# A change to a kernel

A Trainium2 kernel in raw Bass. Each change is traced through the code before it is run; then its result is given, and at the end why.

## The inputs

From the reference program:

~~~python
D_MODEL = 1024
BATCH = 1
SEQ = 2048
DEPTH = 1
DEC_BATCH = 8
DEC_SEQ = 8
PAST_LEN = 16384
PAGE_SIZE = 128
N_MEM = 256
MIX_WIDTH = 2 * D_MODEL
ML_WIDTH = D_MODEL
ML_HEADS = 4
ML_HEAD_DIM = ML_WIDTH // ML_HEADS
CONV_CH = D_MODEL // 2
CONV_K = 3
XA_WIDTH = D_MODEL // 2
XA_HEADS = 4
XA_HEAD_DIM = XA_WIDTH // XA_HEADS
CHUNK = 64
EPS = 1e-6
IN_SIZES = [ML_WIDTH] * 5 + [ML_HEADS, ML_HEADS] + [CONV_CH] * 4 + [XA_WIDTH] * 2
IN_COLS = sum(IN_SIZES)
kernel_name = "hybrid_mlstm_shortconv_memxattn_step"
_drawn_inputs = setup_inputs
def setup_inputs(seed: int = 0) -> dict:
    key = jax.random.key(seed)
    ks = jax.random.split(key, 20)
    nrm = jax.random.normal
    f32 = jnp.float32
    x_prompt = nrm(ks[0], (BATCH, SEQ, D_MODEL), f32)
    x_sample = nrm(ks[1], (DEC_BATCH, DEC_SEQ, D_MODEL), f32)
    state_mlstm_C = 0.05 * nrm(ks[2], (DEPTH, DEC_BATCH, ML_HEADS, ML_HEAD_DIM, ML_HEAD_DIM), f32)
    state_mlstm_n = 0.5 * nrm(ks[3], (DEPTH, DEC_BATCH, ML_HEADS, ML_HEAD_DIM), f32)
    state_mlstm_m = jax.random.uniform(ks[4], (DEPTH, DEC_BATCH, ML_HEADS), f32, 0.0, 4.0)
    state_conv = 0.5 * nrm(ks[5], (DEPTH, DEC_BATCH, CONV_K - 1, CONV_CH), f32)
    cache_mem_k = nrm(ks[6], (DEPTH, DEC_BATCH, N_MEM, XA_HEADS, XA_HEAD_DIM), f32)
    cache_mem_v = nrm(ks[7], (DEPTH, DEC_BATCH, N_MEM, XA_HEADS, XA_HEAD_DIM), f32)
    mem_prompt = nrm(ks[8], (BATCH, N_MEM, D_MODEL), f32)
    g_norm = 1.0 + 0.05 * nrm(ks[9], (DEPTH, D_MODEL), f32)
    w_in = nrm(ks[10], (DEPTH, D_MODEL, IN_COLS), f32) * D_MODEL ** -0.5
    forget_bias = jnp.tile(jnp.linspace(3.0, 6.0, ML_HEADS, dtype=f32), (DEPTH, 1))
    b_if = jnp.concatenate([0.1 * nrm(ks[11], (DEPTH, ML_HEADS), f32),
                            forget_bias + 0.1 * nrm(ks[12], (DEPTH, ML_HEADS), f32)], axis=-1)
    g_head = 1.0 + 0.05 * nrm(ks[13], (DEPTH, ML_WIDTH), f32)
    conv_w = nrm(ks[14], (DEPTH, CONV_K, CONV_CH), f32) * CONV_K ** -0.5
    conv_b = 0.02 * nrm(ks[15], (DEPTH, CONV_CH), f32)
    g_mem = 1.0 + 0.05 * nrm(ks[16], (DEPTH, D_MODEL), f32)
    w_mem_kv = nrm(ks[17], (DEPTH, D_MODEL, 2 * XA_WIDTH), f32) * D_MODEL ** -0.5
    w_out = nrm(ks[18], (DEPTH, MIX_WIDTH, D_MODEL), f32) * MIX_WIDTH ** -0.5
    g_final = 1.0 + 0.05 * nrm(ks[19], (D_MODEL,), f32)
    return {"x_prompt": x_prompt, "x_sample": x_sample,
            "state_mlstm_C": state_mlstm_C, "state_mlstm_n": state_mlstm_n,
            "state_mlstm_m": state_mlstm_m, "state_conv": state_conv,
            "cache_mem_k": cache_mem_k, "cache_mem_v": cache_mem_v,
            "mem_prompt": mem_prompt,
            "g_norm": g_norm, "w_in": w_in, "b_if": b_if, "g_head": g_head,
            "conv_w": conv_w, "conv_b": conv_b, "g_mem": g_mem, "w_mem_kv": w_mem_kv,
            "w_out": w_out, "g_final": g_final}
def setup_inputs(seed=0):
    import zlib
    import numpy as np
    out = dict(_drawn_inputs(seed))
    spreads = {}
    factors = {'g_head': 2.912, 'conv_b': 8.0, 'cache_mem_k': 3.737, 'cache_mem_v': 2.917}
    for name, (base, spread) in spreads.items():
        noise = np.random.default_rng([zlib.crc32(name.encode()), seed]).standard_normal(out[name].shape)
        drawn = base * np.exp(spread * noise) if base else spread * noise
        out[name] = __import__('jax').numpy.asarray(drawn.astype(out[name].dtype))
    for name, factor in factors.items():
        out[name] = (out[name] * factor).astype(out[name].dtype)
    return out
~~~

## The kernel

This version passes the check below. Parts that the changes do not touch are left out, as marked.

~~~python
from contextlib import ExitStack
import concourse.bass as bass
from concourse import mybir
F32 = mybir.dt.float32
F32R = mybir.dt.float32r
ALU = mybir.AluOpType
ACT = mybir.ActivationFunctionType
AX = mybir.AxisListType
P = 128
D = 1024
KD = D // P
T = 2048
DB, DT = 8, 8
# ... lines 14 to 41 left out
def wait(eng, sem, value):
    if isinstance(value, int) and value <= 0:
        return
    eng.wait_ge(sem, value)
def layer(nc, x_prompt, x_sample, st_C, st_n, st_m, st_conv, mem_k, mem_v, mem_prompt,
          g_norm, w_in, b_if, g_head, conv_w, conv_b, g_mem, w_mem_kv, w_out, g_final,
# ... lines 48 to 50 left out
    with ctx:
        S = Semaphores(nc)
# ... lines 53 to 55 left out
        def sb(c, name, shape, dt=F32, side="left"):
            return c.enter_context(nc.sbuf_tensor(name, shape, dt, side=side))
        w = dict(
            qk=dram("scr_qk", (16, P, TT)), xa=dram("scr_xa", (8, P, TT)), vo=dram("scr_vo", (16, P, TT)), z=dram("scr_z", (8, P, TT)),
            yc=dram("scr_yc", (4, P, TT)), acc=dram("scr_acc", (TT, D)),
            gate=dram("scr_gate", (16, TT)), negr=dram("scr_negr", (H, TT)),
            a=dram("scr_a", (H, TT)), g=dram("scr_g", (H, TT)), ws=dram("scr_ws", (H, TT)),
            em=dram("scr_em", (H, TT)), last=dram("scr_last", (2, H * NT)), mprev=dram("scr_mprev", (H * NT,)),
            mkT=dram("scr_mkT", (P, H, NM)),
            wc=dram("scr_wc", (H * NT + H * DB,)))
        bank = [ctx.enter_context(nc.psum_tensor(f"bank{i}", [P, 512], F32)) for i in range(8)]
        ident = sb(ctx, "ident", [P, P])
        columns = gate_columns(lambda *a: sb(ctx, *a))
        raw = sb(ctx, "raw", [P, KD, 512])
        work = sb(ctx, "work", [P, 2120])
        with ExitStack() as c:
            xf = sb(c, "xf", [P, 7, 4, HALF])
        with ExitStack() as c:
            wide = sb(c, "m_wide", [P, 8 * D])
        convw = sb(ctx, "convw", [P, 2, 4, D], F32R)
        late = nc.alloc_semaphore("late_stored")
        acc_late = nc.alloc_semaphore("last_sums_stored")
        with ExitStack() as c01:
            wstage = sb(c01, "wstage", [P, D])
# ... lines 80 to 87 stand in the diff
                project(nc, S, lambda *a: sb(c, *a), bank, ident, w, xf, convw, wstage, xh, xl, rows, gm, junk, raw, work, columns, late, x_prompt,
                        x_sample, g_norm, mem_prompt, g_mem, w_mem_kv, mk_prompt, mv_prompt, w_in, w_out, b_if, g_head, conv_w, conv_b, st_conv, st_m, conv_prompt, conv_sample,
                        m_prompt, m_sample)
        S.phase_done()
        area = sb(ctx, "area", [P, AREA])
        nT = sb(ctx, "nT", [P, 2, DB * H])
        mask, smask = sb(ctx, "mask", [P, P]), sb(ctx, "smask", [P, 4 * DT])
        with ExitStack() as c:
            kv = sb(c, "s_kv", [P, 16, D])
        wmh, wml = sb(ctx, "wm_h", [P, KM, D], F32R), sb(ctx, "wm_l", [P, KM, D], F32R)
        with ExitStack() as c:
            attend(nc, S, lambda *a: sb(c, *a), bank, w, ident, raw, work, convw, late, acc_late, area, nT, mask, smask, kv, wmh, wml, work[:, 2112:2120],
                   mem_k, mem_v, mv_prompt, w_out, x_prompt, x_sample, st_n)
        S.phase_done()
        with ExitStack() as c:
            recur(nc, S, lambda *a: sb(c, *a), bank, w, ident, raw, work, wide, acc_late, area, nT, mask, smask, columns, wmh,
                  wml, g_final, st_C, C_prompt, n_prompt, C_sample, n_sample, y_prompt, y_sample)
# ... lines 105 to 115 left out
HALF = 352
PASS = 2 * HALF
PASSES = TT // PASS
ROW_TILES = [[(PASS * s + max(0, P * i - 64 * (s == 1)), 64 if i == (5, 0, 5)[s] else P) for i in range(6)]
             for s in range(PASSES)]
PRODUCTS = ("A11 B11", "S1 T1", "S2 T2", "A12 B21", "S3 T3", "S4 B22", "A22 T4")
A11, S1, S2, A12, S3, S4, A22 = range(7)
HOME = {(0, 0): A11, (0, 1): A12, (1, 0): S3, (1, 1): A22}
def pieces(s, tile):
    a, n = ROW_TILES[s][tile]
    at = a - PASS * s
    out = []
    for half in range(2):
        lo, hi = max(at, HALF * half), min(at + n, HALF * (half + 1))
        if lo < hi:
            out.append((half, lo - HALF * half, hi - lo, lo - at))
    return out
def x_rows(x_prompt, x_sample, s, tile):
# ... lines 134 to 139 stand in the diff
         ("o", 3), ("qx", 0), ("qx", 1)]
PAIRS = [job for job in ORDER if job[0] != "gate"]
UNITS_A_PASS = len(ORDER)
JOBS = [(s, kind, i) for s in range(PASSES) for kind, i in ORDER]
FIRST_COLUMN = {"qk": COL_QK, "v": COL_TM, "o": COL_TM + D, "z": COL_TM + 2 * D, "qx": COL_XA, "zx": COL_XA + 512}
LOADS, SQUARES, NORMS, BACKS, SUMS = 3, 4, 5, 6, 27
EVERY = 4
def raw_pairs(raw):
    return raw.ap().rearrange("p k n -> p (k n)").rearrange("p (r k n) -> p r k n", r=2, k=KD)
def pair_weights(w_in, kind, i):
    rows = w_in[0].rearrange("(k p) n -> p k n", p=P)
    if kind in ("u", "cv"):
        first, second = {"u": (1, 2), "cv": (0, 3)}[kind]
        return [(slice(P * j, P * (j + 1)), rows[:, :, COL_CV + a * CC + P * i:COL_CV + a * CC + P * (i + 1)])
                for j, a in enumerate((first, second))]
    at = FIRST_COLUMN[kind] + 2 * P * i
    return [(slice(0, 2 * P), rows[:, :, at:at + 2 * P])]
# ... lines 157 to 164 left out
class Counts:
    def __init__(self):
        blocks = pairs = convs = 0
# ... lines 168 to 171 left out
        for s, kind, i in JOBS:
# ... lines 173 to 175 left out
            self.block.append(blocks)
            self.free.append(list(last))
            for b in range(n):
                last[b] = blocks + b + 1
            blocks += n
# ... lines 181 to 205 left out
def project(nc, S, sb, bank, ident, w, xf, convw, wstage, xh, xl, rows, gmem, junk, raw, work, columns, late, x_prompt,
            x_sample, g_norm, mem_prompt, g_mem, w_mem_kv, mk_prompt, mv_prompt, w_in, w_out, b_if,
            g_head, conv_w, conv_b, st_conv, st_m, conv_prompt, conv_sample, m_prompt, m_sample):
    wch, wcl = convw[:, 0], convw[:, 1]
    wraw = raw_pairs(raw)
    wt = sb("wt", [P, 3, 4, P])
    wh, wl = sb("wh", [P, 7, 4, P], F32R), sb("wl", [P, 7, 4, P], F32R)
    snap = sb("snap", [P, 4, HALF])
    stage = sb("stage", [P, 2, 2, PASS])
    xin = sb("xin2", [P, D])
    gx = sb("gx2", [P, D])
    wkv = (*(stage[:, 0].rearrange("p a n -> p (a n)")[:, 0:D], stage[:, 1].rearrange("p a n -> p (a n)")[:, 0:D]),
           snap.ap().rearrange("p a n -> p (a n)")[:, 0:D])
    memT = work[:, 0:KD * NM].rearrange("p (k s) -> p k s", k=KD)
    kvs = work[:, 0:2048].rearrange("p (i n) -> p i n", i=4)
    mkT = xin[:, :].rearrange("p (h s) -> p h s", h=H)
    ss1, sd1, rs1 = (sb(n, [P, NR]) for n in ("ss1", "sd1", "rs1"))
    eps = sb("eps", [P, 1])
# ... lines 224 to 227 left out
    graw = sb("graw", [P, KD, 8])
# ... lines 229 to 255 left out
    def row_count(u):
        return P if u < 2 else ROW_TILES[0][u - 2][1]
    def moved(u):
        return sum(1 if x < 2 else len(pieces(0, x - 2)) for x in range(u + 1))
    def backs(u, kh):
        src = bank[2 * (u % 2) + kh].ap().rearrange("p (k n) -> p k n", k=4)
        if u < 2:
            return [(memT[:, 4 * kh:4 * kh + 4, u * P:(u + 1) * P], src)]
        return [(xf[:, HOME[half, kh], :, to:to + n], src[:, :, at:at + n]) for half, to, n, at in pieces(0, u - 2)]
    def place(q):
        return q % UNITS_A_PASS
    def source(q, b):
# ... lines 268 to 270 left out
        r = wraw[:, CN.pair[q] % 2]
# ... lines 272 to 278 left out
    def blocks(q):
        return 0 if q >= N else 3 if JOBS[q][1] == "gate" else 7
# ... lines 281 to 284 left out
        return at // EVERY if s < PASSES - 1 and at >= 0 and at % EVERY == 0 and at // EVERY < 6 else None
    def dest(q, n):
        s, kind, i = JOBS[q]
        c = slice(PASS * s, PASS * (s + 1))
        to, at = {"qk": (w["qk"], 2 * i), "v": (w["vo"], 2 * i), "o": (w["vo"], 8 + 2 * i), "z": (w["z"], 2 * i),
                  "qx": (w["xa"], 2 * i), "zx": (w["xa"], 4 + 2 * i), "cv": (w["yc"], i)}[kind]
        return to[at + n, :, c]
    def outputs(q):
        p = CN.pair[q] % 2
        return [[stage[:, p, n, HALF * half:HALF * (half + 1)] for half in range(2)] for n in range(2)]
    def before_write(eng, q, n):
        r = CN.pair[q]
        p = r % 2
        wait(eng, S[f"stored{p}{n}"], CN.stored[q][n])
        wait(eng, S["post"], CN.posted[q - 1][0] if q else 0)
    def turned_before(s, i):
        return sum(len(pieces(x + 1, j)) for x in range(s + 1) for j in range(6) if (x, j) < (s, i))
# ... lines 302 to 327 stand in the diff
        sp.wait_ge(S["bif_zero"], 1)
        sp.dma_start(bif[0:8, :], b_if[0].rearrange("(a b) -> a b", b=1)).then_inc(S["bif_loaded"], 16)
        def load(q):
            if q >= N or JOBS[q][1] == "gate":
                return
            r = CN.pair[q]
            if r >= 2:
                old = [x for x in range(q) if JOBS[x][1] != "gate" and CN.pair[x] == r - 2][0]
                sp.wait_ge(S["w_low"], CN.block[old] + 7)
            for cols, src in pair_weights(w_in, *JOBS[q][1:]):
                sp.dma_start(wraw[:, r % 2, :, cols], src).then_inc(S[f"raw_loaded{r % 2}"], 16)
        def store(q):
            if q < 0 or JOBS[q][1] == "gate":
                return
            kind, p = JOBS[q][1], CN.pair[q] % 2
            for n in stored_rows(kind)[::-1]:
                if kind in ("z", "zx"):
# ... lines 345 to 422 left out
        def next_stage(q):
            if q == N - 2:
                sp.wait_ge(S["post"], CN.posts)
                sources = (w["mkT"], w["xa"][0:H, :, 0:P].rearrange("f p t -> p f t"), w["yc"][:, :, 0:P].rearrange("f p t -> p f t"))
                for (a, b), src in zip(WORK_PARTS, sources):
                    sp.dma_start(work[:, a:b].rearrange("p (h t) -> p h t", h=4), src).then_inc(S["out_w_loaded"], 16)
            if q >= N - 2:
                p = CN.pair[q] % 2
                sp.wait_ge(S["w_low"], CN.block[q] + 7)
# ... lines 432 to 456 left out
    def _(pool):
        pool.memset(eps[:, :], EPS).then_inc(S["eps_ready"], 1)
        pool.memset(ident[:, :], 0.0).then_inc(S["ident_zero"], 1)
        pool.wait_ge(S["ident_zero"], 1)
        pool.affine_select(out=ident[:, :], in_=ident[:, :], compare_op=ALU.not_equal, fill=1.0, base=0,
# ... lines 462 to 464 left out
        def combine(q):
# ... lines 466 to 470 left out
            x = wraw[:, r % 2]
            b11, b12, b21, b22 = x[:, 0:4, 0:P], x[:, 0:4, P:2 * P], x[:, 4:8, 0:P], x[:, 4:8, P:2 * P]
            wait(pool, S["w_low"], old + 2 if r else 0)
            pool.tensor_tensor(wt[:, 0], b12, b11, ALU.subtract).then_inc(S["t_ready"], 1)
            pool.wait_ge(S["t_ready"], 4 * r + 1)
            wait(pool, S["w_low"], old + 3 if r else 0)
# ... lines 477 to 479 left out
            wait(pool, S["w_low"], old + 7 if r else 0)
# ... lines 481 to 489 left out
        def rstd(q):
# ... lines 491 to 503 left out
            sync(pool.tensor_scalar(ms[:, c], ms[:, c], 1.0 / D, EPS, ALU.mult, ALU.add))
# ... lines 505 to 527 left out
    def _(pe):
        def product(q, b, out, first):
            pe.wait_ge(S["w_low"], CN.block[q] + b + 1)
# ... lines 531 to 537 left out
        def gates(q):
# ... lines 539 to 541 left out
            for b, parts in ((0, ((6, A11), (7, S1))), (1, ((6, A12),)), (2, ((7, A22),))):
                pe.wait_ge(S["w_low"], CN.block[q] + b + 1)
                for where, x in parts:
                    for k in range(4):
                        pe.matmul(bank[where][:, 0:HALF], wh[:, b, k, :], xh[:, x, k, :], start=(b == 0 and k == 0), stop=False)
                        m = pe.matmul(bank[where][:, 0:HALF], wh[:, b, k, :], xl[:, x, k, :], start=False,
                                      stop=(b > 0 and k == 3))
                m.then_inc(S["product"], 1)
        def turn(q):
# ... lines 551 to 556 left out
            for k in range(KD):
                m = pe.transpose(bank[6 + k // 4][:, (k % 4) * P:(k % 4) * P + n], xin[:n, k * P:(k + 1) * P], ident[:n, :n])
            m.then_inc(S["x_turned2"], 1)
        def turn_columns(q):
# ... lines 561 to 566 left out
            for n, tile in enumerate((gi, gw, gt)):
                m = pe.transpose(bank[6][:, n * R96:(n + 1) * R96], tile[:, :], ident[:R96, :R96])
            for j in range(4):
                for n, tile in enumerate((gi, gw, gt)):
                    m = pe.matmul(bank[7][32 * j:32 * j + DT, 8 * n:8 * n + 8], tile[:, 0:DT],
                                  ident[:R96, H * NT:R96].rearrange("p (h i j) -> p j i h", h=H, i=2)[:, j], start=True,
                                  stop=True, skip_group_check=True)
            m.then_inc(S["columns_turned"], 1)
        def turn_small(q):
# ... lines 576 to 579 left out
            pe.transpose(bank[7][:, 0:88], srow, ident[:88, :88]).then_inc(S["small_turned"], 1)
        def turn_states(q):
# ... lines 582 to 585 left out
            pe.transpose(bank[7][0:72, 0:P], cnew.ap().rearrange("p s w j -> p (s w j)"), ident[:, :]).then_inc(S["states_turned"], 1)
        pe.wait_ge(S["ident_ready"], 1)
        done = [0]
        def key_values(steps):
            for m in range(done[0], done[0] + steps):
                k, st = m // 2, m % 2
                pe.wait_ge(S[f"wkv_loaded{k % 3}"], 16 * (k // 3 + 1))
                for kv in range(2):
                    last = pe.matmul(bank[4 + 2 * st + kv][:, :], memT[:, k, st * P:(st + 1) * P],
                                     wkv[k % 3][:, kv * 512:(kv + 1) * 512], start=(k == 0), stop=(k == KD - 1))
                if st:
                    last.then_inc(S["wkv_used"], 1)
            done[0] += steps
        for u in range(NR):
            n, p = row_count(u), u % 2
            pe.wait_ge(S["rows_normed"], u + 1)
            if u >= 2:
                pe.wait_ge(S["back0"], moved(u - 2))
# ... lines 604 to 610 stand in the diff
                pe.wait_ge(S["back1"], 2)
            if u:
                key_values(1)
        key_values(2 * KD - NR + 1)
        def turn_mem_keys():
            pe.wait_ge(S["kv_copied"], 4)
            for st in range(2):
                for h in range(H):
                    m = pe.transpose(bank[4 + st][:, h * P:(h + 1) * P], kvs[:, 2 * st, h * P:(h + 1) * P], ident[:, :])
                m.then_inc(S["key_turned"], 1)
        for q in range(N):
            if JOBS[q][1] == "gate":
                if q == 1:
                    turn_mem_keys()
                gates(q)
                continue
            if q == 2:
                pe.wait_ge(S["mkT_ready"], 2)
            r = CN.pair[q]
            b, g, h = (bank[3 * (r % 2) + x][:, 0:HALF] for x in range(3))
            wait(pe, S["snap"], 4 * (r - 1))
            product(q, 0, b, True)
            wait(pe, S["out_dve"], 3 * (r - 2) + 2 if r >= 2 else 0)
            product(q, 1, g, True)
            pe.wait_ge(S["snap"], 4 * r + 1)
            product(q, 2, b, False)
            wait(pe, S["out_dve"], 3 * (r - 1))
            product(q, 3, h, True)
            pe.wait_ge(S["snap"], 4 * r + 3)
            product(q, 4, b, False)
            product(q, 5, g, False)
            pe.wait_ge(S["out_dve"], 3 * r + 1)
            product(q, 6, h, True)
            turn(q)
            turn_small(q)
            turn_states(q)
            turn_columns(q)
    @block.scalar
    def _(act):
        def w_high(q, b):
            if b >= blocks(q):
                return
            if JOBS[q][1] == "gate":
                act.wait_ge(S["gd_ready"], 1)
            elif b in (0, 3, 5):
                act.wait_ge(S[f"raw_loaded{CN.pair[q] % 2}"], CN.loaded[q])
            else:
                act.wait_ge(S["t_ready"], made(q, b))
            wait(act, S["product"], CN.free[q][b])
            act.activation(halves(q, b)[0], source(q, b), ACT.Copy).then_inc(S["w_high"], 1)
        def x_high(q, b):
            if first_of_pass(q):
                s = q // UNITS_A_PASS
                if b == 0:
                    act.wait_ge(S["s_made"], 4 * s)
                act.wait_ge(S["product"], CN.block[q - 1] + b + 1)
                act.activation(xh[:, b], xf[:, b], ACT.Copy).then_inc(S["x_high"], 1)
        def evacuate(q, i):
            s, kind, _ = JOBS[q]
            if kind == "gate":
                if i == 2:
# ... lines 672 to 677 left out
                    for half in range(2):
                        act.activation(gst[:, HALF * half:HALF * (half + 1)], bank[6 + half][0:16, 0:HALF], ACT.Identity,
# ... lines 680 to 684 left out
            b, g = (bank[3 * (r % 2) + x][:, 0:HALF] for x in range(2))
            if i in (0, 1, 2, 4):
# ... lines 687 to 692 left out
                act.activation(snap[:, n, :], g if n == 1 else b, ACT.Copy).then_inc(S["snap"], 1)
# ... lines 694 to 718 left out
        def gate_chain(q):
# ... lines 720 to 730 left out
            if at == 24:
                act.wait_ge(S["columns_turned"], 1)
                for n, name in enumerate(("gc", "wsc", "emc")):
                    act.activation(columns[name][:, :, :], bank[6][:, n * R96:n * R96 + H * NT].rearrange("p (h c) -> p h c", h=H),
                                   ACT.Copy).then_inc(S["columns_made"], 1)
                act.wait_ge(S["gate_set"], 7)
                for j in range(4):
                    rows = slice(32 * j, 32 * j + DT)
                    act.activation(columns["sg"][rows], bank[7][rows, 0:24].rearrange("p (n i h) -> p n i h", n=3, i=2),
                                   ACT.Copy).then_inc(S["columns_made"], 1)
        def small_back(q):
            if q == 3:
                act.wait_ge(S["small_turned"], 1)
                act.activation(small[:, :], bank[7][:, 0:88], ACT.Copy).then_inc(S["small_ready"], 1)
                act.activation(work[:, 2112:2120], bank[7][:, 0:8], ACT.Copy).then_inc(S["small_ready"], 1)
            if q == G + 19:
                act.wait_ge(S["states_turned"], 1)
                act.activation(crow, bank[7][0:72, 0:P], ACT.Copy).then_inc(S["crow_ready"], 1)
        def conv_weight(q):
            at = q - G - 4
            if at >= 0 and at % 6 == 0 and at // 6 < 4:
                k = at // 6
                act.wait_ge(S["wstage_loaded"], 16 * (k + 1))
                act.activation(wch[:, k, :], wstage[:, :], ACT.Copy).then_inc(S["wc_high"], 1)
        def squares(q):
# ... lines 756 to 761 left out
            act.wait_ge(S["x_loaded"], 16 * (6 * s + i + 1))
            wait(act, S["x_rstd"], 6 * s + i)
            done = turned_before(s, i)
            wait(act, S["x_back0"], done)
            wait(act, S["x_back1"], done)
            for half in range(2):
                act.activation(bank[6 + half][:n, :], xin[:n, 512 * half:512 * (half + 1)], ACT.Square,
                               accum_out=ss[:n, i, half:half + 1]).then_inc(S["x_squared"], 1)
        def back(q):
            i = turned_tile(q, BACKS)
            if i is None:
                return
            s = q // UNITS_A_PASS
            act.wait_ge(S["x_turned2"], 6 * s + i + 1)
            wait(act, S["x_high"], 7 * (s + 1) if s else 0)
            wait(act, S["x_low"], 7 * (s + 1))
            src = bank[6].ap().rearrange("p (k n) -> p k n", k=4)
            for half, to, n, at in pieces(s + 1, i):
# ... lines 780 to 788 stand in the diff
            act.wait_ge(S["x_turned"], u + 1)
            for dst, src in backs(u, 0):
                act.activation(dst, src, ACT.Copy).then_inc(S["back0"], 1)
        def first_high(b):
            if b in (S1, S2, S3, S4):
                act.wait_ge(S["s_ready"], {S1: 1, S2: 2, S3: 3, S4: 4}[b])
            else:
                act.wait_ge(S["back0"], moved(NR - 1))
# ... lines 797 to 802 stand in the diff
                rows_back(u - 1)
        rows_back(NR - 1)
        for b in range(3):
# ... lines 806 to 818 stand in the diff
                    st, kv = n // 2, n % 2
                    dst = (mk_prompt, mv_prompt)[kv][0, 0].rearrange("s h d -> s (h d)")[st * P:(st + 1) * P, :]
                    act.dma_start(dst, kvs[:, n, :]).then_inc(S["kv_stored"], 16)
            if q == 1 and i == 0:
                for st in range(2):
                    act.wait_ge(S["key_turned"], st + 1)
                    act.activation(mkT[:, :, st * P:(st + 1) * P], bank[4 + st].ap().rearrange("p (h s) -> p h s", h=H),
                                   ACT.Copy).then_inc(S["mkT_ready"], 1)
                act.wait_ge(S["mkT_ready"], 2)
                act.dma_start(w["mkT"], mkT).then_inc(S["kv_stored"], 16)
        for q in range(N):
            for i in range(7):
                evacuate(q, i)
                memory_out(q, i)
                post(q - 1, i)
                w_high(q + 1, i)
                x_high(q + 1, i)
                if i == 3:
                    small_back(q)
                    squares(q)
                    back(q)
                if i == 5:
                    conv_weight(q)
            gate_chain(q)
        for i in range(3):
            post(N - 1, i)
        act.wait_ge(S["columns_made"], 7)
    @block.vector
    def _(dve):
        ch = Chain(dve, S["p_step"])
        dve.memset(bif[:, :], 0.0).then_inc(S["bif_zero"], 1)
        def w_low(q, b):
            if b >= blocks(q):
                return
            dve.wait_ge(S["w_high"], CN.block[q] + b + 1)
            high, _, low = halves(q, b)
            dve.tensor_tensor(low, source(q, b), high.bitcast(F32), ALU.subtract).then_inc(S["w_low"], 1)
        def x_low(q, b):
            if first_of_pass(q):
                s = q // UNITS_A_PASS
                dve.wait_ge(S["x_high"], 7 * s + b + 1)
                dve.tensor_tensor(xl[:, b], xf[:, b], xh[:, b].bitcast(F32), ALU.subtract).then_inc(S["x_low"], 1)
        def evacuate(q, i):
            if JOBS[q][1] == "gate" or i not in (3, 5, 6):
                return
            r = CN.pair[q]
            g, h = (bank[3 * (r % 2) + x][:, 0:HALF] for x in (1, 2))
            (c11, c21), (c12, c22) = outputs(q)
            out, src, add, n = {3: (c11, h, 0, 0), 5: (c12, g, 2, 1), 6: (c21, h, 3, 0)}[i]
            dve.wait_ge(S["product"], CN.block[q] + i + 1)
            dve.wait_ge(S["snap"], 4 * r + add + 1)
            before_write(dve, q, n)
            dve.tensor_tensor(out, src, snap[:, add, :], ALU.add).then_inc(S["out_dve"], 1)
# ... lines 872 to 1002 left out
        def norm(q):
# ... lines 1004 to 1011 left out
            dve.scalar_tensor_tensor(xin[:n, :], xin[:n, :], rs[:n, i:i + 1], gx[:n, :], ALU.mult,
                                     ALU.mult).then_inc(S["x_normed"], 1)
        def back(q):
            i = turned_tile(q, BACKS)
            if i is None:
                return
            s = q // UNITS_A_PASS
            dve.wait_ge(S["x_turned2"], 6 * s + i + 1)
            src = bank[7].ap().rearrange("p (k n) -> p k n", k=4)
            for half, to, n, at in pieces(s + 1, i):
                dve.tensor_copy(xf[:, HOME[half, 1], :, to:to + n], src[:, :, at:at + n]).then_inc(S["x_back1"], 1)
        for tile, value in ((gi, MASKED), (gf, 0.0), (gz, 0.0), (gi2, 0.0), (gf2, 0.0)):
            dve.memset(tile[:, :], value).then_inc(S["gate_set"], 1)
        dve.memset(columns["sg"][:, 0:2], 0.0).then_inc(S["gate_set"], 1)
        dve.memset(columns["sg"][:, 2:3], 1.0).then_inc(S["gate_set"], 1)
        def norm_rows(u):
            n, c = row_count(u), slice(u, u + 1)
            dve.wait_ge(S["std_ready"], u + 1)
            dve.reciprocal(rs1[:n, c], sd1[:n, c]).then_inc(S["rstd_ready"], 1)
# ... lines 1031 to 1037 stand in the diff
            for dst, src in backs(u, 1):
                dve.tensor_copy(dst, src).then_inc(S["back1"], 1)
        def first_low(b):
            dve.wait_ge(S["x_high"], b + 1)
            dve.tensor_tensor(xl[:, b], xf[:, b], xh[:, b].bitcast(F32), ALU.subtract).then_inc(S["x_low"], 1)
        def combine_rows(b):
            at = (S1, S2, S3, S4).index(b)
            if at:
                dve.wait_ge(S["s_ready"], at)
            else:
                dve.wait_ge(S["back0"], moved(NR - 1))
                dve.wait_ge(S["back1"], moved(NR - 1))
# ... lines 1050 to 1057 stand in the diff
        first_low(0)
        combine_rows(S2)
        first_low(1)
        first_low(2)
        for b in range(3):
            w_low(0, b)
        first_low(3)
        w_low(0, 3)
        combine_rows(S3)
        first_low(4)
        w_low(0, 4)
        combine_rows(S4)
        first_low(5)
        w_low(0, 5)
        first_low(6)
        w_low(0, 6)
        dve.wait_ge(S["graw_loaded"], 16)
        dve.tensor_tensor(gd[:, :, :], graw[:, 4:8, :], graw[:, 0:4, :], ALU.subtract).then_inc(S["gd_ready"], 1)
        for q in range(N):
            for i in range(7):
                evacuate(q, i)
                post(q - 1, i)
                gate_chain(q, i)
                if i == 0:
                    conv_weight(q)
                if i == 3:
                    back(q)
                if i == 4:
                    norm(q)
                w_low(q + 1, i)
                x_low(q + 1, i)
        for i in range(7):
            post(N - 1, i)
    ctx.close()
TILES = NT + 1
SAMPLE_JOBS = {7: 0, 11: 1}
AREA = 8200
def tile_slots(area):
    br = [area[:, at:at + 1024].rearrange("p (a h t) -> p a h t", a=2, h=H) for at in (0, 4096)]
    vo = area[:, 1024:3072].rearrange("p (f t) -> p f t", f=16)
    z = area[:, 3072:4096].rearrange("p (f t) -> p f t", f=8)
    v1 = [area[:, at:at + 1028].rearrange("p (h e) -> p h e", h=H) for at in (5120, 6148)]
    return br, vo, z, v1, area[:, 7176:8200]
def load_gates(sp, w, br, t, sem):
    c = slice(t * P, (t + 1) * P)
    sp.dma_start(br[t % 2][:, 0, :, :], w["negr"][:, c].partition_broadcast(P)).then_inc(sem, 16)
    sp.dma_start(br[t % 2][:, 1, :, :], w["a"][:, c].partition_broadcast(P)).then_inc(sem, 16)
def load_rows(sp, w, name, tile, t, sem):
    sp.dma_start(tile, w[name][:, :, t * P:(t + 1) * P].rearrange("f p t -> p f t")).then_inc(sem, 16)
def attend(nc, S, sb, bank, w, ident, raw, work, convw, late, acc_late, area, nT, mask, smask, kv, wmh, wml, gh, mem_k, mem_v, mv_prompt, w_out,
# ... lines 1108 to 1111 left out
    late_h, late_l = sb("x_wx_h", [P, 4, D], F32R), sb("x_wx_l", [P, 4, D], F32R)
# ... lines 1113 to 1115 left out
    res = sb("x_res", [P, 2, D])
    yh, yl = sb("x_yh", [P, KM, P], F32R), sb("x_yl", [P, KM, P], F32R)
    nrow = sb("x_nrow", [DB * H, HD])
    wst_other = sb("x_wst", [P, D])
# ... lines 1120 to 1157 left out
    def _(sp):
# ... lines 1159 to 1170 left out
        def load_x(t):
            if t < TILES:
                wait(sp, S[f"acc_stored{t % 2}"], 16 * (t // 2))
                src = tile_rows(x_rows, t) if t < NT else x_smp
                sp.dma_start(res[0:width(t), t % 2, :], src).then_inc(S[f"x_loaded{t % 2}"], 16)
# ... lines 1176 to 1188 left out
        for t in range(TILES):
# ... lines 1190 to 1208 left out
            if t == NT - 1:
# ... lines 1210 to 1213 left out
                load_rows(sp, w, "vo", vo, 0, S["first_loaded"])
                load_rows(sp, w, "z", z, 0, S["first_loaded"])
# ... lines 1216 to 1243 left out
    def _(pe):
# ... lines 1245 to 1267 left out
        def turn_p(n):
            pe.wait_ge(S["p_ready"], 4 * n + 4)
            wait(pe, S["pT_ready"], 2 * n)
            for g in range(4):
                for s in range(2):
                    m = pe.transpose(bank[TURN[g // 2]][:, (g % 2) * NM + s * P:(g % 2) * NM + (s + 1) * P],
                                     pr[:, g, s * P:(s + 1) * P], ident[:, :])
# ... lines 1275 to 1296 left out
        def turn_pv(i):
            pe.wait_ge(S["s_pv_copied"], i + 1)
            pe.wait_ge(S["s_KT_ready"], s_turned[0])
            for j in range(4):
                m = pe.transpose(bank[SPARE][:, j * P:(j + 1) * P], pvs[:, j, :], ident[:, :])
            m.then_inc(S["s_pv_turned"], 1)
        s_turned = [0]
        def turn_n():
            pe.wait_ge(S["s_n_loaded"], 16)
            for d in range(2):
                m = pe.transpose(bank[SPARE][:, d * DB * H:(d + 1) * DB * H], nrow[:, d * P:(d + 1) * P],
                                 ident[:DB * H, :DB * H])
            m.then_inc(S["s_n_turned"], 1)
        def turn_k(b, half):
# ... lines 1311 to 1316 left out
            for h in (2 * half, 2 * half + 1):
                for s in range(2):
                    m = pe.transpose(bank[SPARE][:, (h % 2) * NM + s * P:(h % 2) * NM + (s + 1) * P],
                                     kraw[:, b % 4, s, h * XD:(h + 1) * XD], ident[:, :])
# ... lines 1321 to 1373 left out
    def _(act):
        def wx_high(k):
            act.activation(wxh[k], late_weights(raw)[:, k - 4, :], ACT.Copy).then_inc(S["wx_high"], 1)
        def conv_high(t):
            if t < TILES:
                wait(act, S[f"yc_loaded{t % 2}"], 16 * ((t + 1) // 2))
                wait(act, S["cv_used"], t)
                act.activation(yh[:, 0:4, 0:width(t)], yc[t % 2][:, :, 0:width(t)], ACT.Copy).then_inc(S["cv_high"], 1)
        def xa_high(t):
# ... lines 1383 to 1387 left out
            act.activation(yh[:, 4:8, 0:width(t)], xst[:, :, :] if t < NT else sy[:, :, :], ACT.Copy).then_inc(S["xa_high"], 1)
        def exps(n):
# ... lines 1390 to 1393 left out
            for g in range(4):
                act.activation(pr[:, g, :], bank[SCORE[g // 2]][:, (g % 2) * NM:(g % 2 + 1) * NM], ACT.Exp,
                               bias=nb[:, g:g + 1], scale=XA_SCALE, accum_out=sums[:, g:g + 1]).then_inc(S["exp_ready"], 1)
        def p_back(n):
            wait(act, S["pv_summed"], sum(k == "t" for k, _ in jobs[:n]))
            wait(act, S["s_pv_summed"], sum(k == "s" for k, _ in jobs[:n]))
            for i in range(2):
                act.wait_ge(S["p_turned"], 2 * n + i + 1)
                act.activation(pT[:, 2 * i:2 * i + 2, :, :],
                               bank[TURN[i]].ap().rearrange("p (h s t) -> p h s t", h=2, s=2), ACT.Copy).then_inc(S["pT_ready"], 1)
        def key_back(b, half):
            if 0 <= b < DB:
                act.wait_ge(S["s_K_turned"], 2 * b + half + 1)
                act.activation(KT[:, b, 2 * half:2 * half + 2, :], bank[SPARE].ap().rearrange("p (h s) -> p h s", h=2),
                               ACT.Copy).then_inc(S["s_KT_ready"], 1)
        def wm_high(k):
            if 0 <= k < KM:
# ... lines 1411 to 1413 left out
                act.activation(wmh[:, k, :], wst[k % 2], ACT.Copy, scale=gh[:, k:k + 1]).then_inc(S["wm_high"], 1)
# ... lines 1415 to 1423 left out
        for t in range(TILES):
# ... lines 1425 to 1429 left out
            for n in todo:
# ... lines 1431 to 1435 left out
                else:
# ... lines 1437 to 1439 left out
                    act.activation(pvs.rearrange("p j e -> p (j e)"), bank[PV][:, :], ACT.Copy).then_inc(S["s_pv_copied"], 1)
# ... lines 1441 to 1443 left out
            if t == 0:
                act.wait_ge(S["s_n_turned"], 1)
                act.activation(nT[:, :, :], bank[SPARE][:, 0:2 * DB * H].rearrange("p (d r) -> p d r", d=2),
                               ACT.Copy).then_inc(S["s_n_copied"], 1)
# ... lines 1448 to 1450 left out
    def _(dve):
# ... lines 1452 to 1465 left out
        def xa_low(t):
            dve.wait_ge(S["xa_high"], t + 1)
            src = xst[:, :, :] if t < NT else sy[:, :, :]
            dve.tensor_tensor(yl[:, 4:8, 0:width(t)], src, yh[:, 4:8, 0:width(t)].bitcast(F32),
# ... lines 1470 to 1540 left out
def recur(nc, S, sb, bank, w, ident, raw, work, wide, acc_late, area, nT, mask, smask, columns, wmh, wml, g_final, st_C, C_prompt,
# ... lines 1542 to 1555 left out
    junk = wide[:, 6144:7168]
# ... lines 1557 to 1561 left out
    gf = sb("m_gf", [P, D])
# ... lines 1563 to 1616 left out
    def _(sp):
# ... lines 1618 to 1628 left out
        def values(t):
            if 0 < t < NT:
                sp.wait_ge(S["vo_turned"], 4 * t)
                load_rows(sp, w, "vo", vo, t, S["vo_loaded"])
        def gates(t):
            if 0 < t < NT:
                sp.wait_ge(S["y_split"], 2 * t)
                load_rows(sp, w, "z", z, t, S["z_loaded"])
# ... lines 1637 to 1675 left out
    def _(pool):
# ... lines 1677 to 1707 left out
        def out_norm(t):
            power("out_squared", t + 1, oss[:, t:t + 1], oms[:, t:t + 1], ors[:, t:t + 1], 1.0 / D, "out_rstd")
# ... lines 1710 to 1728 left out
    def _(pe):
        def turn_keys(t):
# ... lines 1731 to 1735 left out
            for i in range(8):
                m = pe.transpose(bank[1 + i // 4][:, (i % 4) * P:(i % 4 + 1) * P], qk[:, p, 8 + i, :], ident[:, :])
# ... lines 1738 to 1793 left out
        def turn_vo(t, a):
# ... lines 1795 to 1801 left out
            for i in range(8 * a, 8 * a + 8):
                b = vo_bank(t, i // 4)
                m = pe.transpose(bank[b][:, (i % 4) * P:(i % 4 + 1) * P], vo[:, i, :], ident[:, :])
                if i % 4 == 3:
                    m.then_inc(S["vo_turned"], 1)
        def unit_turn_vo(u):
            pe.wait_ge(*unit_loads(u))
            pe.wait_ge(S["v_ready"], 2 * (2 * u + 1) + 2)
            for a in range(4):
                m = pe.transpose(bank[3][:, a * P:(a + 1) * P], svo[a], ident[:, :])
            m.then_inc(S["s_vo_turned"], 1)
        def turn_y(t):
# ... lines 1814 to 1817 left out
            for i in range(8):
                m = pe.transpose(bank[3 + i // 4][:, (i % 4) * P:(i % 4 + 1) * P],
                                 th[t % 2][:, i * P:(i + 1) * P], ident[:, :])
                if i % 4 == 3:
                    m.then_inc(S["y_turned"], 1)
        def turn_n():
            pe.wait_ge(S["s_n_kept"], UNITS)
            pe.wait_ge(S["s_y_out"], 2 * UNITS)
            for d in range(2):
                m = pe.transpose(bank[SPARE][:DB * H, d * P:(d + 1) * P], nT[:, d, :], ident[:, :])
            m.then_inc(S["s_n_back"], 1)
        def unit_front(t, u):
# ... lines 1830 to 1833 left out
            for d in range(2):
                pe.transpose(bank[SPARE][:, d * P:(d + 1) * P], skp[:, p, d, :], ident[:, :])
# ... lines 1836 to 1854 left out
        def unit_turn_y(t, u):
            pe.wait_ge(S["s_y_ready"], u + 1)
            wait(pe, S["C_updated"], updates_before(t + 1))
            for d in range(2):
                m = pe.transpose(bank[SPARE][:, d * P:(d + 1) * P], so[:, u % 2, d * P:(d + 1) * P], ident[:, :])
# ... lines 1860 to 1898 left out
    def _(act):
# ... lines 1900 to 1905 left out
        def keys(t):
# ... lines 1907 to 1909 left out
            for h in range(H):
                act.wait_ge(S["k_turned"], 2 * t + h // 2 + 1)
                act.activation(kw[:, h, :], bank[1 + h // 2][:, (h % 2) * HD:(h % 2 + 1) * HD], ACT.Copy,
                               scale=wsc[:, h, t:t + 1]).then_inc(S["kw_ready"], 1)
        def squares(t):
# ... lines 1915 to 1917 left out
            for h in range(H):
                act.wait_ge(S["t1_ready"], 4 * t + h + 1)
                wait(act, S["squares_ready"], 4 * t + h)
                act.activation(junk[:, 0:HD], th[p][:, h * HD:(h + 1) * HD], ACT.Square,
                               scale=rden[:, h:h + 1], accum_out=ssq[:, h:h + 1]).then_inc(S["squares_ready"], 1)
        def out_square(s):
# ... lines 1924 to 1926 left out
            act.activation(junk[r, :], acc[r, s % ACC, :], ACT.Square, accum_out=oss[r, s:s + 1]).then_inc(S["out_squared"], 1)
        def vo_back(t):
# ... lines 1929 to 1932 left out
            for a in range(2):
                act.wait_ge(S["vo_turned"], 4 * t + a + 1)
                act.activation(v1[p][:, 2 * a:2 * a + 2, 0:HD], bank[vo_bank(t, a)].ap().rearrange("p (h e) -> p h e", h=2),
                               ACT.Copy).then_inc(S["v_ready"], 1)
# ... lines 1937 to 1941 left out
        def unit_vo_back(u):
# ... lines 1943 to 1947 left out
            for j in range(4):
                rows = slice(32 * j, 32 * j + DT)
                act.activation(sv[rows, p, j, 0:HD], bank[3][rows, 0:HD], ACT.Copy).then_inc(S["s_v_ready"], 1)
            act.activation(so[:, p, :], bank[3][:, HD:2 * HD], ACT.Tanh, scale=0.5).then_inc(S["s_vo_ready"], 1)
        def y_high(t):
            wait(act, S["out_summed"], 2 * t if t < NT - 1 else 2 * (NT - 1))
            for i in range(2):
                act.wait_ge(S["y_gated"], 2 * t + i + 1)
                act.activation(yh[:, 4 * i:4 * i + 4, :], z[:, 4 * i:4 * i + 4, :], ACT.Copy).then_inc(S["y_high"], 1)
# ... lines 1957 to 1961 left out
        def unit_front(u):
# ... lines 1963 to 1969 left out
            act.activation(skw[:, :, :], bank[SPARE][:, 0:2 * P].rearrange("p (d x) -> p d x", d=2), ACT.Copy,
                           scale=swsc[:, i, h:h + 1]).then_inc(S["s_kw_ready"], 1)
        def unit_square(u):
# ... lines 1973 to 1976 left out
            act.activation(junk[:, 0:HD], so[:, u % 2, :], ACT.Square, scale=srden[:, :],
                           accum_out=sssq[:, :]).then_inc(S["s_squared"], 1)
# ... lines 1979 to 2003 left out
        act.activation(syh[:, :, :], sy[:, :, :], ACT.Copy).then_inc(S["s_y_high"], 1)
        act.wait_ge(S["s_n_back"], 1)
        act.activation(nrow[:, :], bank[SPARE][:DB * H, 0:HD], ACT.Copy).then_inc(S["s_n_out"], 1)
# ... lines 2007 to 2173 left out
_INS = ["x_prompt", "x_sample", "state_mlstm_C", "state_mlstm_n", "state_mlstm_m", "state_conv", "cache_mem_k",
        "cache_mem_v", "mem_prompt", "g_norm", "w_in", "b_if", "g_head", "conv_w", "conv_b", "g_mem", "w_mem_kv",
        "w_out", "g_final"]
_OUTS = [(1, T, D), (DB, DT, D), (1, 1, H, HD, HD), (1, 1, H, HD), (1, 1, H), (1, 1, 2, CC), (1, 1, NM, H, XD),
# ... lines 2178 to 2189 left out
~~~

## The check

Each version is built for the chip and then run in the instruction-level simulator with its race detector on. The run must end, and the outputs must be finite and agree with the reference within bounds. A version can fail by a data race, a semaphore race, a deadlock, NaN or inf, wrong values, a read of memory that it has not written, or a refusal by the build. The simulator fills memory that was never written with NaN and refuses most reads of bytes that still belong to an earlier tile.

## Change 1, to the kernel above

~~~diff
--- before.py
+++ after.py
@@ -80,8 +80,8 @@
             spare = sb(c01, "spare", [P, 640])
             xh = sb(c01, "xh", [P, 7, 4, HALF], F32R)
             with ExitStack() as c:
-                sb(c, "xl_front", [P, 28 * HALF - 6 * D])
-                rows = sb(c, "rows", [P, 4, D])
+                sb(c, "xl_front", [P, 28 * HALF - (SLOTS + 2) * D])
+                rows = sb(c, "rows", [P, SLOTS, D])
                 gm, junk = sb(c, "gm", [P, D]), sb(c, "junk", [P, D])
             xl = sb(c01, "xl", [P, 7, 4, HALF], F32R)
             with ExitStack() as c:
@@ -134,6 +134,7 @@
     a, n = ROW_TILES[s][tile]
     return x_prompt[0, a:a + n, :] if a < T else x_sample.rearrange("b t d -> (b t) d")
 NR = 8
+SLOTS = 7
 ORDER = [("v", 0), ("gate", 0), ("v", 1), ("u", 0), ("qk", 0), ("cv", 0), ("qk", 1), ("u", 1), ("qk", 2), ("cv", 1),
          ("qk", 3), ("u", 2), ("qk", 4), ("cv", 2), ("qk", 5), ("u", 3), ("qk", 6), ("cv", 3), ("qk", 7), ("z", 0),
          ("v", 2), ("z", 1), ("v", 3), ("z", 2), ("o", 0), ("z", 3), ("o", 1), ("zx", 0), ("o", 2), ("zx", 1),
@@ -302,26 +303,26 @@
     @block.sync
     def _(sp):
         def load_rows(u):
-            wait(sp, S["x_turned"], u - 3)
+            wait(sp, S["x_turned"], u - SLOTS + 1)
             src = mem_prompt[0, u * P:(u + 1) * P, :] if u < 2 else x_rows(x_prompt, x_sample, 0, u - 2)
-            sp.dma_start(rows[:row_count(u), u % 4, :], src).then_inc(S[f"rows_loaded{u % 4}"], 16)
+            sp.dma_start(rows[:row_count(u), u % SLOTS, :], src).then_inc(S[f"rows_loaded{u % SLOTS}"], 16)
         def load_kv(k):
             wait(sp, S["wkv_used"], k - 2)
             sp.dma_start(wkv[k % 3], w_mem_kv[0, k * P:(k + 1) * P, :]).then_inc(S[f"wkv_loaded{k % 3}"], 16)
         load_rows(0)
         sp.dma_start(gmem[:, :], row_bcast(g_mem[0], P)).then_inc(S["gm_loaded"], 16)
         load_rows(1)
+        load_rows(2)
         load_kv(0)
         sp.dma_start(gx[:, :], row_bcast(g_norm[0], P)).then_inc(S["gain_loaded"], 16)
-        load_rows(2)
         load_rows(3)
+        load_rows(4)
         load_kv(1)
-        load_rows(4)
         load_rows(5)
-        sp.dma_start(wraw[:, 0, :, :], pair_weights(w_in, *PAIRS[0])[0][1]).then_inc(S["raw_loaded0"], 16)
         load_rows(6)
         load_kv(2)
         load_rows(7)
+        sp.dma_start(wraw[:, 0, :, :], pair_weights(w_in, *PAIRS[0])[0][1]).then_inc(S["raw_loaded0"], 16)
         for k in range(3, KD):
             load_kv(k)
         sp.dma_start(graw[:, :, :], w_in[0, :, COL_IF:COL_IF + 8].rearrange("(k p) n -> p k n", p=P)).then_inc(S["graw_loaded"], 16)
@@ -604,7 +605,7 @@
                 pe.wait_ge(S["back1"], moved(u - 2))
             for k in range(KD):
                 m = pe.transpose(bank[2 * p + k // 4][:, (k % 4) * P:(k % 4) * P + n],
-                                 rows[:n, u % 4, k * P:(k + 1) * P], ident[:n, :n])
+                                 rows[:n, u % SLOTS, k * P:(k + 1) * P], ident[:n, :n])
             m.then_inc(S["x_turned"], 1)
             if u == 1:
                 pe.wait_ge(S["back0"], 2)
@@ -780,9 +781,9 @@
                 act.activation(xf[:, HOME[half, 0], :, to:to + n], src[:, :, at:at + n], ACT.Copy).then_inc(S["x_back0"], 1)
         def square_rows(u):
             n, c = row_count(u), slice(u, u + 1)
-            act.wait_ge(S[f"rows_loaded{u % 4}"], 16 * (u // 4 + 1))
+            act.wait_ge(S[f"rows_loaded{u % SLOTS}"], 16 * (u // SLOTS + 1))
             wait(act, S["rows_squared"], u)
-            act.activation(junk[:n, :], rows[:n, u % 4, :], ACT.Square, accum_out=ss1[:n, c]).then_inc(S["rows_squared"], 1)
+            act.activation(junk[:n, :], rows[:n, u % SLOTS, :], ACT.Square, accum_out=ss1[:n, c]).then_inc(S["rows_squared"], 1)
             act.wait_ge(S["rows_squared"], u + 1)
             act.activation(sd1[:n, c], ss1[:n, c], ACT.Sqrt, scale=1.0 / D, bias=eps[:n, :]).then_inc(S["std_ready"], 1)
         def rows_back(u):
@@ -797,6 +798,8 @@
                 act.wait_ge(S["back1"], moved(NR - 1))
             act.activation(xh[:, b], xf[:, b], ACT.Copy).then_inc(S["x_high"], 1)
         act.wait_ge(S["eps_ready"], 1)
+        act.activation(sd1[:, 0:1], eps[:, :], ACT.Sqrt).then_inc(S["sqrt_table"], 1)
+        act.wait_ge(S["sqrt_table"], 1)
         for u in range(NR):
             square_rows(u)
             if u:
@@ -806,13 +809,18 @@
             first_high(b)
         for b in range(3):
             w_high(0, b)
-        for b in range(3, 7):
+        for b in (3, 4):
             first_high(b)
             w_high(0, b)
-        act.wait_ge(S["wkv_used"], KD)
-        for i in range(4):
-            act.activation(kvs[:, i, :], bank[4 + i][:, :], ACT.Copy).then_inc(S["kv_copied"], 1)
         def memory_out(q, i):
+            if q == 0 and i == 1:
+                for b in (5, 6):
+                    first_high(b)
+                    w_high(0, b)
+            if q == 0 and i == 3:
+                act.wait_ge(S["wkv_used"], KD)
+                for n in range(4):
+                    act.activation(kvs[:, n, :], bank[4 + n][:, :], ACT.Copy).then_inc(S["kv_copied"], 1)
             if q == 0 and i in (3, 5):
                 act.wait_ge(S["kv_copied"], 4)
                 for n in (i - 3, i - 2):
@@ -1031,7 +1039,7 @@
             dve.wait_ge(S["rstd_ready"], u + 1)
             if u in (0, 2):
                 dve.wait_ge(S["gain_loaded" if u else "gm_loaded"], 16)
-            dve.scalar_tensor_tensor(rows[:n, u % 4, :], rows[:n, u % 4, :], rs1[:n, c], (gmem if u < 2 else gx)[:n, :],
+            dve.scalar_tensor_tensor(rows[:n, u % SLOTS, :], rows[:n, u % SLOTS, :], rs1[:n, c], (gmem if u < 2 else gx)[:n, :],
                                      ALU.mult, ALU.mult).then_inc(S["rows_normed"], 1)
         def rows_back(u):
             dve.wait_ge(S["x_turned"], u + 1)
@@ -1050,8 +1058,10 @@
             first, second, op = ((S3, A22, ALU.add), (S1, A11, ALU.subtract), (A11, S3, ALU.subtract), (A12, S2, ALU.subtract))[at]
             dve.tensor_tensor(xf[:, b], xf[:, first], xf[:, second], op).then_inc(S["s_ready"], 1)
         for u in range(NR):
+            if u == 2:
+                rows_back(1)
             norm_rows(u)
-            if u:
+            if u not in (0, 2):
                 rows_back(u - 1)
         rows_back(NR - 1)
         combine_rows(S1)
~~~

### Trace

1. Hunks in order.
- Allocation: `xl_front` becomes `28 * HALF - (SLOTS + 2) * D` and `rows` gets `SLOTS` slots. `gm` and `junk` keep their sizes.
- `SLOTS = 7` is added.
- SP: `load_rows` uses `u % SLOTS`, waits `x_turned` at `u - SLOTS + 1`, and uses semaphores `rows_loaded0..6`. The row and weight loads are reordered.
- PE: the transpose reads `rows[:n, u % SLOTS, ...]`.
- ACT: `square_rows` is re-indexed. A one-column Sqrt into `sd1[:, 0:1]` with `sqrt_table` is added.
- ACT: `first_high`/`w_high` for b = 5, 6 and the four `kvs` copies move into `memory_out`, at q = 0, i = 1 and i = 3.
- DVE: `norm_rows` is re-indexed, and `rows_back(1)` moves ahead of `norm_rows(2)`.

2. Space. 28 * 352 = 9856 floats. The front is 9856 - 9216 = 640, rows 7168, gm and junk 2048, which sum to 9856. That is exactly the size of `xl`, as before (3712 + 4096 + 2048), so SBUF use does not grow.

3. Does the new overlap hurt? `xl[:, 0]` covers floats 0 to 1407 and rows slot 0 covers 640 to 1663, so `first_low(0)` now writes over a row slot. DVE issues it after `rows_back(7)`, which waits `x_turned` 8. By then all eight transposes have finished reading, each after its DMA, square and normalisation. The last `junk` write precedes `std_ready` 8, on which `norm_rows(7)` waits. The overlap is ordered.

4. Slot reuse. For u = 0 to 6, `u - 6` is at most 0 and `wait` returns. For u = 7 the slot is 0 and the wait is `x_turned` >= 1, which is row 0's transpose. That transpose followed `rows_normed` 1, and so the square as well. The reader waits `rows_loaded0` at 16 * (7 // 7 + 1) = 32; for u = 3 it waits `rows_loaded3` at 16. One semaphore never has two row loads in flight, because the second is issued after the first was consumed. No fault here.

5. Can SP block on itself? `load_rows(7)` needs `x_turned` 1, hence row 0 and `gm_loaded`, both issued earlier. `load_kv(2)` has value 0 and no wait. The first pair's weights follow `load_rows(7)`, and nothing before `x_turned` 1 needs them. `load_kv(3)` needs `wkv_used` 1, which comes from `key_values` step 1 at u = 2. That step needs row 2, `gx` and weights 0, all queued earlier. SP proceeds.

6. DVE row loop. u = 0: norm 0. u = 1: norm 1, back 0. u = 2: back 1, norm 2. u = 3: norm 3, back 2. u = 7: norm 7, back 6, then back 7. Each back occurs once. `rows_back(1)` needs `x_turned` 2, which needs `rows_normed` 2, already given. PE's later wait for `back1` 2 is then met.

7. The added Sqrt follows `wait_ge(S["eps_ready"], 1)`, reads the written `eps`, and writes one fp32 column in SBUF. `square_rows(0)` rewrites it only after `sqrt_table` 1. Operands are legal, and DVE reads `sd1` only after `std_ready`. The `Semaphores` class is left out, so how the new names are provided is not visible.

8. Moving the `wkv_used` wait: `wkv[2]` is `snap` and `wkv[0]` is in `stage`. Could `evacuate(0, 0)` overwrite `snap` while PE still reads key-value weights? The exact product wait in that function is left out. PE issues all 16 key-value steps (7 + 9) before `product(0, 0, ...)`. The TensorE skill page says matmuls start and complete in program order, so a product increment covers those reads. DVE's stage writes wait on `product` themselves. The copies themselves wait `wkv_used` 8 before overwriting `memT` in `work`, and `turn_mem_keys` waits `kv_copied` 4 before writing banks 4 and 5.

9. Now the moved high parts. ACT before the main loop issues `first_high` for b = 0, 1, 2, 3, 4 only, so `x_high` reaches 5. The remaining two sit under `if q == 0 and i == 1`. What does ACT meet before that point? The loop body for q = 0, i = 0 is `evacuate(0, 0)`, `memory_out(0, 0)`, `post(-1, 0)`, `w_high(1, 0)`, `x_high(1, 0)`. The product for `evacuate(0, 0)` is attainable: it concerns block 0, whose high and low parts precede.

10. `w_high(1, 0)`: `ORDER` has `("gate", 0)` at index 1, so `JOBS[1][1] == "gate"`. `blocks(1)` is 3 and b = 0 passes the early return. The next line is `act.wait_ge(S["gd_ready"], 1)`, so ACT waits here at i = 0, before reaching i = 1.

11. Who raises `gd_ready`? The DVE line `dve.tensor_tensor(gd[:, :, :], ...).then_inc(S["gd_ready"], 1)`. It stands after `first_low(5)`, `w_low(0, 5)`, `first_low(6)` and `w_low(0, 6)` in DVE's stream. `first_low(5)` begins `dve.wait_ge(S["x_high"], b + 1)`, that is 6. With five increments issued, DVE stops there.

12. Could another source bring `x_high` to 6? The increments are in `first_high` and in ACT's `x_high(q, b)`. The latter is on the same engine, after the blocked `w_high(1, 0)`. `first_high(5)` is also on ACT, one trip later. The cycle is: ACT at `gd_ready` 1 needs DVE past `first_low(5)`; DVE at `x_high` 6 needs ACT's `first_high(5)`, which follows the ACT wait. Both streams are in order, so neither can pass.

13. In the earlier version `for b in range(3, 7)` raised `x_high` to 7 before the loop, and DVE then reached `gd_ready`. Moving two blocks behind `w_high(1, 0)` closes the cycle. PE meanwhile stops at `product(0, 5, ...)` for `w_low` 6 at the latest.

14. Weighing: the slot change, overlap, row order and `snap` reuse all hold on the printed lines. The unseen semaphore class is a slight unknown. The ACT-DVE cycle depends on no timing and is met in the first trip of the main loop. The forecast is that the run will not end: ACT will wait for `gd_ready` and DVE for `x_high`.

Verdict before the run: it deadlocks (chance of passing: 2 in 100).

### Result

The version deadlocked.

~~~text
DeadlockException: Deadlock detected!
simulate(): machine quiescent with 15 timeline(s) still parked — deadlock:
  Core 0: ACT waits for DVE, DVE waits for ACT.
  Core 0: ACT is stuck at I-12054 (EventSemaphore, just before kernel.py:661): gd_ready_0 (Sem185) is 0 and must be >= 1. DVE I-15857 (TensorTensor, kernel.py:1085) would add 1, but comes 4 instructions after I-15849, where DVE is stuck.
  Core 0: DVE is stuck a
~~~

## Trying a fix

Step 12 found this cycle: ACT at I-12054 sees gd_ready_0 at 0, needing 1. DVE is stuck at I-15849, four instructions before I-15857; its own line is cut. Blocks 5 and 6 must precede `w_high(1, 0)`, which also keeps the `w_high` count in block order.

~~~diff
--- before.py
+++ after.py
@@ -814,5 +814,5 @@
             w_high(0, b)
         def memory_out(q, i):
-            if q == 0 and i == 1:
+            if q == 0 and i == 0:
                 for b in (5, 6):
                     first_high(b)
~~~

`memory_out(0, 0)` precedes `w_high(1, 0)`, so `x_high` and `w_high` both reach 7 first and DVE can raise `gd_ready`. `first_high(5)` needs `s_ready` 4, which DVE gives after `w_low(0, 4)`, already attainable. The four copies stay at i = 3, before PE's gate products reuse banks 6 and 7. The remaining risk is an early bank or `work` user in left-out lines, now met before those copies; it looks small. Chance of passing: 86 in 100.

The patched version passed the check.

The pass confirms that with blocks 5 and 6 at i = 0 the cycle is gone; the patched version was not run on a chip. The patch cures the order, adding no wait. It gives up a little of the deferral: the two blocks now precede `evacuate(0, 1)`, while the four `kvs` copies stay at i = 3. No other printed place needs mending. The other hunks passed only together, so none is proven alone.

## Why change 1 failed

The deciding rule comes from the code: each engine runs its stream in order, so a wait can be met only by an increment that does not itself stand behind that wait. Before the change, all seven `first_high` calls stood ahead of `w_high(1, 0)`, the first place where ACT waits for DVE's `gd_ready`.

A chip would hang too; the Trainium skill's page "Debugging Trainium Hangs" lists unsatisfiable waits as a cause of hangs.

The trace in hindsight. The forecast was right. Steps 9 to 12 decided it, and they hold. Recounted: 640 + 7168 + 2048 = 9856 floats, 7 + 9 = 16 key-value steps, `blocks(1)` = 3. Step 13's bound for PE holds; the printed waits stop it sooner, at `snap` 3 before `product(0, 4)`, because ACT has likely raised only 1, part of its `evacuate` being left out. The build and run got as far as `gd_ready`, so the unseen `Semaphores` class of step 7 did not stop this version. Step 8 noted that the product wait in ACT's `evacuate` is left out; the pass of the patched version raises no objection there.

To carry over. When work that raises a semaphore is moved later on one engine, list every wait that engine now meets first, and check whether each one's increment stands, directly or through the waits of further engines, behind a wait on the moved work.
